# A change to a kernel

A Trainium2 kernel in Tile. Each change is traced through the code before it is run; then its result is given, and at the end why.

## The inputs

From the reference program:

~~~python
D_MODEL = 1024
BATCH = 1
SEQ = 512
DEPTH = 1
EPS = 1e-6
NEG_INF = -1e30
FORCE_SCORE = 1e4
N_BRANCH = 3
GMLP_WIDTH = 1024
GMLP_GROUPS = 4
GMLP_GROUP_DIM = GMLP_WIDTH // GMLP_GROUPS
GMLP_CHUNK = 128
NSA_HEADS = 16
NSA_KV_GROUPS = 4
NSA_HEAD_DIM = 64
NSA_HPG = NSA_HEADS // NSA_KV_GROUPS
NSA_Q_WIDTH = NSA_HEADS * NSA_HEAD_DIM
NSA_KV_WIDTH = NSA_KV_GROUPS * NSA_HEAD_DIM
CMP_BLOCK = 32
CMP_STRIDE = 16
CMP_HIDDEN = 256
SEL_BLOCK = 64
SEL_TOP_N = 16
WINDOW = 512
NSA_Q_CHUNK = 64
RNN_WIDTH = 1024
RNN_HEADS = 16
RNN_HEAD_DIM = RNN_WIDTH // RNN_HEADS
CONV_WIDTH = 4
LRU_C = 8.0
D_FF = -(-8 * D_MODEL // (3 * 256)) * 256
IN_SPLITS = (GMLP_WIDTH, GMLP_WIDTH, NSA_Q_WIDTH, 6 * NSA_KV_WIDTH, N_BRANCH * NSA_HEADS, RNN_WIDTH, RNN_WIDTH, N_BRANCH * D_MODEL)
D_IN = sum(IN_SPLITS)
kernel_name = "hybrid_gmlp_nsa_rglru_block"
~~~

The reference program's inputs, by name, type and shape:

~~~text
x: float32 [1, 512, 1024]
g_pre_mix: float32 [1, 1024]
g_post_mix: float32 [1, 1024]
g_pre_ffn: float32 [1, 1024]
g_post_ffn: float32 [1, 1024]
w_in: float32 [1, 1024, 9776]
gmlp_ln_g: float32 [1, 1024]
gmlp_ln_b: float32 [1, 1024]
gmlp_ws: float32 [1, 4, 128, 128]
gmlp_bs: float32 [1, 4, 128]
nsa_pe_k: float32 [1, 32, 64]
nsa_pe_v: float32 [1, 32, 64]
nsa_wk1: float32 [1, 2048, 256]
nsa_wk2: float32 [1, 256, 64]
nsa_wv1: float32 [1, 2048, 256]
nsa_wv2: float32 [1, 256, 64]
rnn_conv_w: float32 [1, 4, 1024]
rnn_conv_b: float32 [1, 1024]
rnn_wa: float32 [1, 16, 64, 64]
rnn_ba: float32 [1, 1024]
rnn_wx: float32 [1, 16, 64, 64]
rnn_bx: float32 [1, 1024]
rnn_lam: float32 [1, 1024]
w_br_a: float32 [1, 1024, 1024]
w_br_b: float32 [1, 1024, 1024]
w_br_c: float32 [1, 1024, 1024]
w_o: float32 [1, 1024, 1024]
w_ffn_in: float32 [1, 1024, 5632]
w_ffn_out: float32 [1, 2816, 1024]
~~~

## The kernel

This version passes the check below. Parts that the changes do not touch are left out, as marked.

~~~python
from contextlib import ExitStack, nullcontext
import concourse.bass as bass
import concourse.tile as tile
from concourse import mybir
from concourse._compat import with_exitstack
import concourse._compat as _compat
def _quiet(msg, *args, **kwargs):
    pass
_compat.warn_once_per_call_stack = _quiet
_compat.log.warn_once_per_call_stack = _quiet
try:
    import concourse.bass as _b
    _b.log.warn_once_per_call_stack = _quiet
except Exception:
    pass
F32 = mybir.dt.float32
F32R = mybir.dt.float32r
I32 = mybir.dt.int32
AF = mybir.ActivationFunctionType
OP = mybir.AluOpType
PSUM = bass.MemoryType.PSUM
S = 512
D = 1024
NK = 8
G = 4
NCMP = 31
NFF = 22
EPS = 1e-6
GELU_K = 0.044715
GELU_C = 0.7978845608028654
V_PRE, V_POST, V_PREF, V_POSTF, V_LNG, V_LNB = 0, 8, 16, 24, 32, 40
V_CW, V_CB, V_BA, V_BX, V_LAM = 48, 80, 88, 96, 104
NVEC = 112
T_XR, T_U, T_CMP, T_QKV, T_MG = 0, 16, 24, 28, 40
OUT_SHAPE = (S, D)
@with_exitstack
def hybrid_block(ctx: ExitStack, tc: tile.TileContext, A, out):
    nc = tc.nc
    V, SC, GP, PE, SY = nc.vector, nc.scalar, nc.gpsimd, nc.tensor, nc.sync
    const = ctx.enter_context(tc.tile_pool(name="const", bufs=1))
    mid = ctx.enter_context(tc.tile_pool(name="mid", bufs=1))
    stage = ctx.enter_context(tc.tile_pool(name="stage", bufs=2))
    merge = ctx.enter_context(tc.tile_pool(name="merge", bufs=1))
    wts = ctx.enter_context(tc.tile_pool(name="wts", bufs=2))
    big = ctx.enter_context(tc.tile_pool(name="big", bufs=1))
    early = tc.tile_pool(name="early", bufs=1)
    shared = early.__enter__()
    phase = [None]
    TAGS = {"h": 4, "y": 4, "m": 2}
    PHASES = ({"slab": 3, "wab": 2, "vt": 2, "xc": 1}, {"q": 2, "k": 1, "v": 1, "P": 2, "yb": 2, "mask": 1}, {"mo": 4, "x": 2, "gb": 1, "f": 1, "w2": 1})
    BANKS = [{"mm": 6, "tr": 2}, {"mm": 3, "sc": 2, "tr": 2, "o": 1}, {"mm": 6, "tr": 2}]
    psum = [None, None, None]
    def next_banks(i):
        if psum[0]:
            psum[0].__exit__(None, None, None)
        psum[0] = tc.tile_pool(name=f"psum{i}", bufs=1, space=PSUM, reuse_waits="tile")
        psum[1:] = psum[0].__enter__(), BANKS[i]
    def next_phase(i):
        if phase[0]:
            phase[0].__exit__(None, None, None)
        if i == 2:
            early.__exit__(None, None, None)
        phase[0] = tc.tile_pool(name=f"phase{i}", bufs=1, reuse_waits="tile")
        pool = phase[0].__enter__()
        for t in PHASES[i]:
            phase_pool[t] = (pool, PHASES[i][t])
    phase_pool = {}
    cnt = [0]
    def nm(s):
        cnt[0] += 1
        return f"{s}_{cnt[0]}"
    def slab(name, dt=F32, tag="slab", shape=(4, S)):
        pool, bufs = (merge if tag == "m" else big, TAGS[tag]) if tag in TAGS else phase_pool[tag]
        return pool.tile([128, *shape], dt, tag=tag, name=nm(name), bufs=bufs)
    def row(name, dt=F32, tag="row"):
        return mid.tile([128, S], dt, tag=tag, name=nm(name), bufs={"row": 6, "q32": 2, "tg": 2}[tag])
    def bank(tag):
        return psum[1].tile([128, S], F32, tag=tag, name=nm(tag), bufs=psum[2][tag])
    class Pair:
        def __init__(self, name, dt=F32, tag="slab"):
            self.t = [slab(name, dt, tag) for _ in range(2)]
        def __getitem__(self, k):
            return self.t[k // 4][:, k % 4, :]
    def f32(ap):
        return ap.bitcast(F32)
    def split(src, hi, lo, lo_eng=None):
        res["hi"] = SC.activation(hi, src, AF.Copy)
        e = lo_eng or V
        if e is GP:
            GP.tensor_sub(lo, src, f32(hi))
        else:
            res["lo"] = V.tensor_sub(lo, src, f32(hi))
    res = {}
    wlist = []
    def w_in(*tiles):
        wlist.extend((A["w_in"][t], None) for t in tiles)
    wlist += [(A["w_v"][i], None) for i in range(8)]
    w_in(T_CMP, *range(T_XR, T_XR + 8, 2))
    wlist.append((A["w_gate"], "gate"))
    w_in(*range(T_XR + 1, T_XR + 8, 2), T_CMP + 1, *range(T_XR + 8, T_XR + 16, 2), *range(T_XR + 9, T_XR + 16, 2),
         T_CMP + 2, T_CMP + 3)
    w_in(T_MG + 16, T_MG + 17)
    for j in range(8):
        wlist.append((A["w_br"][2, j], None))
        if j < 6:
            w_in(T_MG + 18 + j)
    w_in(*range(T_U, T_U + 8), *range(T_QKV, T_QKV + 3))
    wlist += [(A["w_vp"][0, i], None) for i in range(2)]
    FILL = (3, 2, 3, 8)
    fill = []
    for j in range(8):
        fill += [(A["w_in"][T_MG + j], None), (A["w_br"][0, j], None)]
    for g in range(G):
        wlist += fill[:FILL[g]]
        fill = fill[FILL[g]:]
        if g < G - 1:
            w_in(*range(T_QKV + 3 * g + 3, T_QKV + 3 * g + 6))
        if g == 1:
            wlist += [(A["w_vp"][1, i], None) for i in range(2)]
    w_in(T_MG + 8, T_MG + 9)
    for j in range(8):
        wlist.append((A["w_br"][1, j], None))
        if j < 6:
            w_in(T_MG + 10 + j)
    wlist += [(A["w_o"][k], t) for k, t in enumerate(["h"] * 4 + ["f"] + ["m"] * 2 + [None])]
    HEAD, LASTV = 2, 2
    wlist += [(A["w_fi"][i], "h" if i < 4 else None) for i in range(2 * HEAD)]
    W0 = len(wlist) - 2 * HEAD
    wlimit = [len(wlist)]
    NQ, NP = 4, NFF // 2
    NS = 2 * NQ
    fo = {}
    for n in (1, 2, 5, 6, 3, 7, 4):
        if n == 4:
            wlist += [(A["w_fo"][NP + i], None) for i in range(NS, NP)]
        wlist += [((n, q), None) for q in range(NQ)]
    wlist += [(A["w_fo"][i], None) for i in range(NS, NP)]
    wready = {}
    wnext = [0]
    wfirst = []
    def wload(upto):
        while wnext[0] < min(upto, wlimit[0]):
            i = wnext[0]
            ap, tag = wlist[i]
            if isinstance(ap, tuple):
                hi = wts.tile([128, 1024], F32R, tag="hi", name=nm("hi"), bufs=3)
                lo = wts.tile([128, 1024], F32R, tag="lo", name=nm("lo"), bufs=3)
                fo["prep"](*ap, hi, lo)
                wready[i] = (hi, lo)
                wnext[0] += 1
                continue
            raw = stage.tile([128, 1024], F32, tag="raw", name=nm("raw"), bufs=2)
            parts = [slice(0, 512), slice(512, 1024)] if i == 0 else [slice(0, 1024)]
            for n, p in enumerate(parts):
                (SC if i == n == 0 else SY).dma_start(raw[:, p], ap[:, p])
                if i == 0:
                    x_in(n + 1)
            if tag == "gate":
                hi = lo = wts.tile([128, 1024], F32R, tag="hi", name=nm("hi"), bufs=3)
                SC.activation(hi, raw, AF.Copy)
                r, h = (t.rearrange("p (k m) -> p k m", m=128)[:, :, 64:] for t in (raw, hi))
                V.tensor_sub(h, r, f32(h))
                wready[i] = (hi, lo)
                wnext[0] += 1
                continue
            if tag:
                u = slab("u", F32R, tag, (2, 1024))
                hi, lo = u[:, 0], u[:, 1]
            else:
                hi = wts.tile([128, 1024], F32R, tag="hi", name=nm("hi"), bufs=3)
                lo = wts.tile([128, 1024], F32R, tag="lo", name=nm("lo"), bufs=3)
            todo = [(raw[:, p], hi[:, p], lo[:, p], V) for p in parts]
            if i == 0:
                wfirst.extend(todo)
            else:
                split(*todo[0])
            wready[i] = (hi, lo)
            wnext[0] += 1
    wcur = [0]
    def unit():
        i = wcur[0]
        wcur[0] += 1
        wload(i + 3)
        return wready.pop(i)
    def passes(ps, hi, lo, xh, xl, m=128, n0=0, n1=S):
        t = 0
        for k in range(NK):
            for w, x in ((hi, xh), (hi, xl), (lo, xh)):
                res["mm"] = PE.matmul(ps[:m, n0:n1], w[:, k * 128:k * 128 + m], x[k][:, n0:n1], start=(t == 0),
                          stop=(t == 3 * NK - 1))
                t += 1
                if t % 6 == 0 and t < 3 * NK:
                    yield
    def matrix(ps, xh, xl, m=128):
        hi, lo = unit()
        yield from passes(ps, hi, lo, xh, xl, m)
    next_phase(0)
    next_banks(0)
    def const0(shape, name):
        return phase_pool["slab"][0].tile(shape, F32, name=name, bufs=1)
    xt = Pair("xt", tag="m")
    def x_in(k):
        SY.dma_start(xt[k], A["xT"][:, k, :])
    x_in(0)
    vec = const0([128, NVEC], "vec")
    SY.dma_start(vec, A["vec"])
    wload(1)
    ones = const0([128, 128], "ones")
    V.memset(ones, 1.0)
    warm = const.tile([128, 1], F32, name="warm")
    V.memset(warm, 0.0)
    SC.activation(warm, warm, AF.Exp)
    ident = const.tile([128, 128], F32, name="ident")
    GP.memset(ident, 0.0)
    GP.affine_select(ident, ident, pattern=[[-1, 128]], compare_op=OP.not_equal, fill=1.0,
                     base=0, channel_multiplier=1)
    cmask = shared.tile([128, 4, 32], F32, name="cmask")
    GP.memset(cmask, 0.0)
    GP.affine_select(cmask, cmask, pattern=[[128, 4], [-16, 32]], compare_op=OP.is_ge,
                     fill=-1e30, base=-31, channel_multiplier=1)
    V.memset(cmask[:, :, 31:32], -1e30)
    seen = const.tile([128, 1], F32, name="seen")
    GP.memset(seen, 1.0)
    GP.affine_select(seen, seen, pattern=[[0, 1]], compare_op=OP.is_ge, fill=0.0, base=-31,
                     channel_multiplier=1)
    def rsqrt(dst, src, n, scale, eps):
        a = const.tile([128, 8], F32, tag="rs_a", name=nm("rs_a"), bufs=2)[:, :n]
        ib = const.tile([128, 8], I32, tag="rs_i", name=nm("rs_i"), bufs=2)[:, :n]
        t = const.tile([128, 8], F32, tag="rs_t", name=nm("rs_t"), bufs=2)[:, :n]
        V.tensor_scalar(a, src, scale, eps, op0=OP.mult, op1=OP.add)
        V.tensor_scalar(ib, a.bitcast(I32), 1, None, op0=OP.logical_shift_right)
        V.tensor_scalar(dst.bitcast(I32), ib, -1.0, float(0x5F3759DF), op0=OP.mult, op1=OP.add)
        for _ in range(3):
            V.tensor_mul(t, dst, dst)
            V.scalar_tensor_tensor(t, t, -0.5, a, op0=OP.mult, op1=OP.mult)
            V.scalar_tensor_tensor(dst, t, 1.5, dst, op0=OP.add, op1=OP.mult)
    def rsqrt2(dst, src, n, under=None):
        a = const.tile([128, 8], F32, tag="rs_a", name=nm("rs_a"), bufs=2)[:, :n]
        t = const.tile([128, 8], F32, tag="rs_t", name=nm("rs_t"), bufs=2)
# ... lines 240 to 250 left out
    def spread(ps, col):
        for c in range(4):
            PE.matmul(ps[:, c * 128:(c + 1) * 128], col[:, c:c + 1].to_broadcast([128, 128]), ident,
                      start=True, stop=True)
# ... lines 255 to 259 left out
    def scaled(k):
        g = vec[:, V_PRE + k:V_PRE + k + 1]
        SC.activation(gh[k], xt[k], AF.Copy, scale=g)
        V.scalar_tensor_tensor(gl[k], xt[k], g, f32(gh[k]), op0=OP.mult, op1=OP.subtract)
    x_in(3)
    for k in range(2):
        scaled(k)
        split(*wfirst.pop(0))
    wload(2)
    for k in range(4, NK):
# ... lines 270 to 272 left out
    wload(3)
    xr = [slab("xrow", shape=(2, D)) for _ in range(2)]
    SY.dma_start(xr[0], A["x"][:, 0:2, :])
    wload(4)
    SY.dma_start(xr[1], A["x"][:, 2:4, :])
    for k in range(4, NK):
        scaled(k)
    ssx = const.tile([128, 4], F32, name="ssx")
    rstd = const.tile([128, 4], F32, name="rstd")
    rmul = const.tile([128, 3, 4], F32, name="rmul")
    rbs = row("rbs")
    half = const0([128, 3, 8], "half")
    def norm():
# ... lines 286 to 303 left out
        for k in range(NK):
            t = row("h32")
            V.scalar_tensor_tensor(t, xt[k], vec[:, V_PRE + k:V_PRE + k + 1], rbs, op0=OP.mult, op1=OP.mult)
            split(t, hh[k], hl[k])
            yield
        V.tensor_scalar(half[:, 0], vec[:, V_BX:V_BX + 8], 0.5, None, op0=OP.mult)
# ... lines 310 to 337 left out
    def gelu2(x, dst, c=None):
        s = row("gs")
        SC.activation(s, x, AF.Square, scale=GELU_K ** 0.5 if c is None else rmul[:, 0, c:c + 1])
        V.scalar_tensor_tensor(s, s, 1.0, x, op0=OP.add, op1=OP.mult)
        SC.activation(s, s, AF.Tanh, scale=GELU_C if c is None else rmul[:, 1, c:c + 1])
        V.scalar_tensor_tensor(dst, s, 1.0, x, op0=OP.add, op1=OP.mult)
    wab = {}
    def load_wab():
        raw = slab("wabr", shape=(2, NK, 128))
        SY.dma_start(raw, A["wab"])
        hi = slab("wabh", F32R, "wab", (2, NK, 128))
        lo = slab("wabl", F32R, "wab", (2, NK, 128))
        wab["hi"], wab["lo"] = hi, lo
        for _ in range(4):
            yield
        for k in range(0, NK, 2):
            split(raw[:, :, k:k + 2], hi[:, :, k:k + 2], lo[:, :, k:k + 2])
            yield
    yc = {}
# ... lines 357 to 364 left out
        def cw(w):
            return vec[:, V_CW + 8 * w + k:V_CW + 8 * w + k + 1]
# ... lines 367 to 404 left out
    def rg_tile(b, c):
        ps = bank("mm")
        yield from matrix(ps, hh, hl)
        gelu2(ps, rec[b]["GG"][:, c, :])
        rec[b]["gelu"] = c + 1
    def rec_out(b):
        yc["h", b], yc["l", b] = slab("ych", F32R, "y"), slab("ycl", F32R, "y")
        for c in range(4):
            while rec[b].get("gelu", 0) <= c:
                yield
            y = row("yc32")
            V.tensor_mul(y, rec[b]["TI"][:, c, :], rec[b]["GG"][:, c, :])
            split(y, yc["h", b][:, c, :], yc["l", b][:, c, :])
            yield
# ... lines 419 to 424 left out
        GP.affine_select(wsT, wsT, pattern=[[0, G], [1, 128]], compare_op=OP.is_ge, fill=0.0,
                         base=0, channel_multiplier=-1)
# ... lines 427 to 437 left out
        def product(c, i, kk, t, hi, lo):
            k = 2 * i + kk
            x, w = ((gh, hi), (gl, hi), (gh, lo))[t]
            res["mm"] = PE.matmul(b[c], x[k][:, c * 128:(c + 1) * 128], w[:, kk * 512:kk * 512 + 512],
                                  start=(k == 0 and t == 0), stop=(k == NK - 1 and t == 2))
# ... lines 443 to 464 left out
    def v_norm():
        st = const0([128, 4, 2, 6], "bnst")
        ag = const.tile([128, 4, 2], F32, name="bnag")
        sd = const.tile([128, 2, 4], F32, name="bnsd")
# ... lines 469 to 483 left out
    def u_tile(j):
# ... lines 485 to 496 left out
        cb = shared.tile([128, 1, 128], F32, tag="cb", name=nm("cb"), bufs=2)
# ... lines 498 to 507 left out
    gates = shared.tile([128, 4, 64], F32, name="gates")
    kcb = shared.tile([128, G, 64], F32, name="kcb")
    vch = shared.tile([128, S], F32R, name="vch")
    vcl = shared.tile([128, S], F32R, name="vcl")
# ... lines 512 to 532 left out
    def cmp_tile(i):
# ... lines 534 to 537 left out
        X = comp[kv]
# ... lines 539 to 551 left out
    def compress(kv):
# ... lines 553 to 555 left out
        w2 = const0([128, 2, 64], nm("cw2"))
# ... lines 557 to 559 left out
        X = [slab("x1", shape=(G, 8, 32)), comp[kv]]
# ... lines 561 to 580 left out
        V.scalar_tensor_tensor(t, t, 1.0, pv, op0=OP.add, op1=OP.mult)
        SC.activation(t, t, AF.Tanh, scale=GELU_C)
        V.scalar_tensor_tensor(h, t, 1.0, pv, op0=OP.add, op1=OP.mult)
# ... lines 584 to 611 left out
    at = {}
    done = set()
    yb = {}
    def q_tile(g, p):
        if p == 0:
            at[g] = dict(q=slab("q", F32R, "q"), q32=[None, None])
        Q = at[g]["q"]
# ... lines 619 to 629 left out
    def k_tile(g):
        K = slab("K", F32R, "k", (2, 2, S))
        at[g]["k"] = K
        ps = bank("mm")
        yield from matrix(ps, hh, hl)
        for br in range(2):
            src = ps[64 * br:64 * br + 64]
            for h in range(2):
                SC.activation(K[64 * h:64 * h + 64, 0, br, :], src, AF.Copy)
            for h in range(2):
                V.tensor_sub(K[64 * h:64 * h + 64, 1, br, :], src, f32(K[64 * br:64 * br + 64, 0, br, :]))
        yield
    def v_pair(n):
        us = [unit() for _ in range(2)]
        bs = [bank("mm") for _ in range(2)]
        for c in range(4):
# ... lines 646 to 654 left out
            if c == 1:
                while n == 1 and 1 not in done:
                    yield
                VV = slab("V", F32R, "v", (4, 2, 2, 2, 64))
# ... lines 659 to 665 left out
    def cmp_attn(g):
# ... lines 667 to 674 left out
        P = row("pc").rearrange("p (a h n) -> p a h n", a=4, h=4)
        P3 = P.rearrange("p a h n -> p (a h) n")
        st = mid.tile([128, 2, 4, 4], F32, tag="pcst", name=nm("pcst"), bufs=2)
# ... lines 678 to 681 left out
        V.tensor_reduce(s0, P3, axis=mybir.AxisListType.X, op=OP.max)
# ... lines 683 to 686 left out
        V.tensor_reduce(s0, P3, axis=mybir.AxisListType.X, op=OP.add)
# ... lines 688 to 694 left out
        PT = [row("pct", F32R) for _ in range(2)]
# ... lines 696 to 707 left out
    class Unit:
        po = {}
        def __init__(self, g, a, brs):
            self.g, self.a, self.brs, self.n = g, a, brs, 128 * (a + 1)
            self.blocks = [(br, kt) for br in brs for kt in range(a + 1)]
            self.pt = {}
        def part(self, j, br):
            o = self.brs.index(br) * self.n
            return self.T[:, j, o:o + self.n]
        def scores(self, j):
            g, a, n, brs = self.g, self.a, self.n, self.brs
            w = len(brs)
            if j == 0:
                self.T = slab("P", tag="P")
                self.st = mid.tile([128, 3, 4, w], F32, tag="ast", name=nm("ast"), bufs=3)
# ... lines 723 to 746 left out
        def turn(self, br, kt):
            pt = bank("tr")
            for j in range(4):
                PE.transpose(pt[:, j * 128:(j + 1) * 128], self.part(j, br)[:, kt * 128:(kt + 1) * 128], ident)
            ph, pl = row("ph", F32R), row("pl", F32R)
            split(pt, ph, pl)
            self.pt[br, kt] = ph, pl
        def values(self, br, kt):
# ... lines 755 to 759 left out
            for t, x in enumerate((ph, pl)):
                PE.matmul(po, VV[:, kt, g % 2, br].rearrange("p i d -> p (i d)"), x,
                          start=(br == 0 and kt == 0 and t == 0), stop=(br == 1 and kt == a and t == 1))
            if br == 1 and kt == a:
                o = Unit.po.pop((g, a)).rearrange("p (c r q) -> p c r q", c=2, r=2)
                for r in range(2):
# ... lines 766 to 769 left out
    def mask_in():
        mask[0] = slab("mask", tag="mask", shape=(S,))
        GP.memset(mask[0], 0.0)
        GP.affine_select(mask[0][:, 384:], mask[0][:, 384:], pattern=[[-1, 128]], compare_op=OP.is_ge,
                         fill=-1e30, base=0, channel_multiplier=1)
    def attention(fills):
        slot = [0]
        LAG_T, LAG_V, LAG_C, LAG_K = 3, 3, 4, 3
        def steps(g, slots):
            units = [Unit(g, 0, (0, 1)), Unit(g, 1, (0, 1))] + [Unit(g, a, (br,)) for a in range(2, 4) for br in range(2)]
            SQ = [(n, j) for n in range(len(units)) for j in range(4)]
            TQ = [(n, b) for n, u in enumerate(units) for b in u.blocks]
            VQ = list(TQ)
# ... lines 783 to 786 left out
            while SQ or TQ or VQ:
# ... lines 788 to 791 left out
                while room > 0:
                    if VQ and tslot.get(VQ[0], 1e9) + LAG_V <= t and g in cmp_done:
                        n, b = VQ.pop(0)
                        units[n].values(*b)
                        c = 0.43
                    elif TQ and sdone.get(TQ[0][0], 1e9) + LAG_T <= t and len(TQ) + 3 > len(VQ):
                        n, b = TQ.pop(0)
                        units[n].turn(*b)
# ... lines 800 to 802 left out
                        c = 0.41
                    elif SQ and ns < 2 and (SQ[0][0] < 2 or SQ[0][0] - 2 in tdone):
                        n, j = SQ.pop(0)
                        ns += 1
# ... lines 807 to 818 left out
        def cmp_step():
            wait[0] += 1
            if wait[0] % LAG_C == 0:
                next(nxt[0], None)
        def compressed(g):
            yield from cmp_attn(g)
            cmp_done.add(g)
        for g, fill in enumerate(fills):
# ... lines 827 to 830 left out
            for kind, gen in fill:
                while kind == "k" and more:
                    more = next(body, False)
                    slot[0] += 1
                    cmp_step()
                for _ in gen:
                    slot[0] += 1
                    age += 1
                    cmp_step()
                    if age > LAG_K and next(body, None) is None:
                        more = False
                        done.add(g)
# ... lines 843 to 851 left out
    def yb_split(tile, k0, k1):
        if k0 == 0:
            yb["h"], yb["l"] = Pair("ybh", F32R, "y"), Pair("ybl", F32R, "y")
        ks = list(range(k0, k1))
        for w in tile:
            if ks:
                k = ks.pop(0)
                split(yb["y"][k], yb["h"][k], yb["l"][k])
            yield w
        for k in ks:
            split(yb["y"][k], yb["h"][k], yb["l"][k])
    mg = {}
    def gate_part(b, j):
        ps = bank("mm")
        yield from matrix(ps, hh, hl)
        t = row("tg", tag="tg")
        mg[b, j] = t
        res["tanh"] = SC.activation(t, ps, AF.Tanh, scale=0.5)
    def branch_part(b, j, y):
        ps = bank("mm")
        yield from matrix(ps, y["h"], y["l"])
        if "m" not in mg:
            mg["m"] = Pair("merged", tag="m")
        t = mg.pop((b, j))
# ... lines 876 to 878 left out
        else:
            V.scalar_tensor_tensor(t, t, 1.0, ps, op0=OP.add, op1=OP.mult)
            V.tensor_add(m, m, t)
            if b == "b":
                if j == 0:
                    mg["h"], mg["l"] = Pair("mh", F32R, "mo"), Pair("ml", F32R, "mo")
                split(m, mg["h"][j], mg["l"][j])
    def rows_in():
        gb = slab("gb", tag="gb", shape=(2, D))
        res["gb"] = gb
        SC.dma_start(gb[:, 0], bass.AP(tensor=A["grow"].tensor, offset=A["grow"].offset, ap=[[0, 128], [1, D]]))
# ... lines 890 to 892 left out
        V.tensor_scalar(gb[:, 1], gb[:, 1], -0.5, None, op0=OP.mult)
        xs = [slab("xr", tag="x", shape=(2, D)) for _ in range(2)]
        for i in range(2):
            SC.dma_start(xs[i], A["x"][:, 2 * i:2 * i + 2, :])
        res["x"] = [xs[c // 2][:, c % 2, :] for c in range(4)]
        res["ss"] = const.tile([128, 4, 4], F32, name="ss")
# ... lines 899 to 901 left out
    def wo_pass(c0):
# ... lines 903 to 906 left out
        for k in range(NK):
# ... lines 908 to 910 left out
            for c in (c0, c0 + 1):
                q = slice(c * 128, (c + 1) * 128)
                for f in range(2):
                    fs = slice(f * 512, f * 512 + 512)
                    for t, (x, w) in enumerate(((mg["h"], hi), (mg["h"], lo), (mg["l"], hi))):
                        res["mm"] = PE.matmul(b[c, f], x[k][:, q], w[:, fs], start=(k == 0 and t == 0),
                                  stop=(k == NK - 1 and t == 2))
                yield
        res["wo", c0] = b
    ff = {"h": {}, "l": {}, "r": []}
    def wo_norm(c0):
# ... lines 922 to 950 left out
        for f in range(2):
            for c in cs:
                n = row("xn")
                fs = slice(f * 512, f * 512 + 512)
                res["xn"] = V.scalar_tensor_tensor(n, res["x"][c][:, fs], ss[:, 3, c:c + 1], gb[:, 1, fs],
                                       op0=OP.mult, op1=OP.mult)
                pt = res.pop("pt", None) or bank("tr")
# ... lines 958 to 960 left out
                q = slice(c * 128, (c + 1) * 128)
                if c == c0 and f == 0:
                    ff["x", c0 // 2] = slab("xf", tag="m" if c0 else "f", shape=(2, 4, 256))
                t = ff["x", c0 // 2][:, f, :, (c - c0) * 128:(c - c0) * 128 + 128]
                SC.activation(t, pt.rearrange("p (k t) -> p k t", k=4), AF.Copy)
                split(t, res["fh"].t[f][:, :, q], res["fl"].t[f][:, :, q])
                if c0 == 0:
                    res["fhi"] = res["hi"]
                yield 1
                if c0 and (c, f) == (c0, 1):
                    yield 1
    def f_raw(j):
        if j % 4 == 0:
            ff["t"] = ff["slab", j // 4] = (ff["f0"] if j == 0 else slab("f", tag=["f", "gb"][j // 4 - 1]) if j < 12 else
                       ff["hf"][j // 4 - 3] if j < 20 else ff["raw"][1].rearrange("p u (a n) -> p (u a) n", n=S))
        ff["r"].append(ff["t"][:, j % 4, :])
        return ff["r"][j]
    def ffn_out(j, pg, pu):
        s = row("silu")
        res["silu"] = SC.activation(s, pg, AF.Silu)
        V.tensor_mul(f_raw(j), s, pu)
    def f_split(i):
        t = slab("fs", F32R, "w2" if i == NS else "y", (2, 2, S))
        for j in range(2):
            ff["h"][2 * i + j], ff["l"][2 * i + j] = t[:, j, 0, :], t[:, j, 1, :]
            split(ff["r"][2 * i + j], t[:, j, 0, :], t[:, j, 1, :])
    def ffn_head(n):
        us, bs = [], []
        for i in range(2 * n):
            us.append(unit())
            bs.append(bank("mm"))
            yield from passes(bs[i], *us[i], res["fh"], res["fl"], n1=256)
            yield
        z, y = ff["zy"] = bank("mm")[:, :256], bank("mm")
        yield from product_parts(z, n, "a11", 11)
        yield from product_parts(y[:, :256], n, "a12", 21)
        for j in range(n):
            for k0 in range(0, NK, 4):
                for i in (2 * j, 2 * j + 1):
                    hi, lo = us[i]
                    for k in range(k0, k0 + 4):
                        for t, (w, x) in enumerate(((hi, res["fh"]), (hi, res["fl"]), (lo, res["fh"]))):
                            PE.matmul(bs[i][:, 256:], w[:, k * 128:k * 128 + 128], x[k][:, 256:], start=(k == t == 0),
                                      stop=(k == NK - 1 and t == 2))
                        if k % 2:
                            yield
            ffn_out(j, bs[2 * j], bs[2 * j + 1])
    def tokens():
        x1, x2 = ff["x", 0], ff["x", 1]
        b11, b21, b12, b22 = (x.rearrange("p h k t -> p h (k t)")[:, i] for x in (x1, x2) for i in range(2))
        src = {1: b11, 2: b22, 3: b12, 4: b21}
        t = {n: slab("t", F32R, "mo", (2, 4, 256)) for n in (1, 2, 3, 4)}
        ff["b"].update({n: (t[n][:, 0], t[n][:, 1]) for n in t})
        def make(n):
            if n == 1:
                V.tensor_sub(b11, b11, b12)
            elif n == 3:
                V.scalar_tensor_tensor(b12, b12, -1.0, b22, op0=OP.mult, op1=OP.subtract)
            elif n == 2:
                V.tensor_sub(b22, b22, b11)
            else:
                V.tensor_sub(b21, b21, b22)
        def halve(n):
            split(src[n], *(t[n].rearrange("p i k t -> p i (k t)")[:, i] for i in range(2)))
        return make, halve
    def first_weights():
        ff["raw"] = [slab("rawp", tag="w2", shape=(2, 1024))]
        pair_load(HEAD)
        for _ in range(9):
            yield
        w = [tuple(wts.tile([128, 1024], F32R, tag=t, name=nm(t), bufs=3) for t in ("hi", "lo")) for _ in range(3)]
        ff["ring"] = w
        ff["prep"] = pair_prep(HEAD)
        for _ in range(4):
            next(ff["prep"])
            yield
    def last_weights():
        for _ in range(4):
            yield
        with tc.issue_after(res["xr"].ins), tc.issue_after(res["root0"].ins):
            next(ff["prep"], None)
        yield
        while ("x", 1) not in ff:
            yield
        ff["f0"] = slab("f", tag="m")
        yield
    def begin_pairs():
        make, halve = tokens()
        make(1)
        yield 1
        halve(1)
        yield 1
        pair_buffers()
# ... lines 1054 to 1056 left out
        yield 1
        halve(2)
        yield 1
        halve(3)
        make(4)
        ff["raw"].append(slab("rawp", tag="m", shape=(2, 1024)))
        pair_load(HEAD + 1)
        yield 1
        yield 1
        halve(4)
        yield 1
    wa = {}
    def pair_buffers():
        first = slab("f", tag="h")
        ff["unit"] = [slab("u", F32R, "h", (2, 1024)) for _ in range(2)]
        ff["hf"] = [first, slab("f", tag="h")]
        ff["ring"] += [(u[:, 0], u[:, 1]) for u in ff["unit"]]
    def pair_load(j):
        if HEAD <= j < NFF:
            SY.dma_start(ff["raw"][(j - HEAD) % 2], A["w_fi"][2 * j:2 * j + 2].rearrange("u p n -> p u n"))
    def pair_prep(j):
        if j >= NFF:
            return
        raw = ff["raw"][(j - HEAD) % 2]
        r4 = raw.rearrange("p u (h n) -> p (u h) n", h=2)
        a11, a12, a21, a22 = (r4[:, i] for i in range(4))
        g = [ff["ring"][(3 * (j - HEAD) + i) % 5] for i in range(3)]
        w = wa[j] = {}
        def halves(u, *names):
            for i, n in enumerate(names):
                w[n] = tuple(t[:, 512 * i:512 * i + 512] for t in u)
        split(raw[:, 0], *g[0])
        halves(g[0], "a11", "a12")
        s13 = stage.tile([128, 1024], F32, tag="raw", name=nm("s13"), bufs=2)
        V.tensor_tensor(s13.rearrange("p (i n) -> p i n", i=2), r4[:, 0:4:3], a21[:, None, :].to_broadcast([128, 2, 512]),
                        op=OP.subtract)
        yield
        split(s13, *g[1])
        halves(g[1], "s3", "s1")
        yield
        w["a22"] = row("a22h", F32R, "tg"), row("a22l", F32R, "q32")
        split(a22, *w["a22"])
        V.tensor_add(a21, s13[:, 512:], a11)
        yield
        V.tensor_sub(a22, a12, a21)
        yield
        split(raw[:, 1], *g[2])
        halves(g[2], "s2", "s4")
        pair_load(j + 2)
        yield
    def product_parts(ps, j, a, b, start=True):
        (hi, lo), (xh, xl) = wa[j][a], ff["b"][b]
        for k in range(4):
            for t, (w, x) in enumerate(((hi, xh), (hi, xl), (lo, xh))):
                res["mm"] = PE.matmul(ps, w[:, k * 128:k * 128 + 128], x[:, k], start=(start and k == t == 0),
                                      stop=(k == 3 and t == 2), skip_group_check=True)
            if k % 2:
                yield
    def pairs():
        def product(*a):
            for _ in product_parts(*a):
                pass
        def last(j):
            z, r1, r2 = wa[j]["z"], wa[j]["r1"], wa[j]["r2"]
            product(z, j, "a22", 4, False)
            SC.activation(r2[:, :256], z, AF.Copy)
            V.tensor_mul(f_raw(j), r1, r2)
            del wa[j]
        for j in range(HEAD, NFF):
            prep = pair_prep(j + 1)
            z, y = ff["zy"] if j == HEAD else (bank("mm")[:, :256], bank("mm"))
            r1, r3 = row("r1"), row("r3")
            if j > HEAD:
                product(z, j, "a11", 11)
            SC.activation(r1[:, :256], z, AF.Copy)
            yield
            product(y[:, 256:], j, "s1", 1, j > HEAD)
            SC.activation(r3[:, :256], y[:, 256:], AF.Copy)
            if j == NFF - 1:
                down_load(0)
            next(prep, None)
            yield
            if j > HEAD:
                last(j - 1)
            next(prep, None)
            yield
            product(z, j, "s2", 2, False)
            SC.activation(r1[:, 256:], z, AF.Copy)
            if j == NFF - 1:
                down_load(1)
            next(prep, None)
            yield
            if j > HEAD:
                product(y[:, :256], j, "a12", 21, False)
            next(prep, None)
            yield
            product(y[:, 256:], j, "s4", 22, False)
            V.tensor_add(r1, y, r1)
            res["silu"] = SC.activation(r1, r1, AF.Silu)
            next(prep, None)
            yield
            r2 = row("r2")
            product(z, j, "s3", 3, False)
            SC.activation(r2[:, 256:], z, AF.Copy)
            V.tensor_add(r2[:, 256:], r2[:, 256:], r3[:, :256])
            wa[j].update(z=z, r1=r1, r2=r2)
            next(prep, None)
            yield
            if j >= NFF - NQ:
                fo_sum("s1", j - NFF + NQ)
                fo_sum("s3", j - NFF + NQ)
        wlimit[0] = len(wlist)
        wload(2 * HEAD + W0 + 1)
        ff["last"] = last
        yield
    def fo_rows(k, h, q):
        w = A["w_fo"][NP * h + 2 * q:NP * h + 2 * q + 2].rearrange("u p n -> p u n")
        return w[:, :, 512 * k:512 * k + 512]
    def down_load(m):
        t = slab("bs", tag="mo", shape=(2, 2, S))
        for i in range(2):
            q = 2 * (m % 2) + i
            fo["c" if m < 2 else "d", q] = t[:, i]
            SY.dma_start(t[:, i], fo_rows(m // 2, m // 2, q))
    def down_begin():
        s1 = slab("fs1", tag="w2", shape=(NQ, 2, 256))
        for q in range(NQ):
            f = ff["slab", q]
            for i in range(2):
                for h in range(2):
                    fo[f"a{h + 1}{i + 1}", q] = f[:, i:4:2, 256 * h:256 * h + 256]
            fo["s1", q] = s1[:, q]
        fo["n"] = 0
        fo["a"] = {}
        def prep(n, q, hi, lo):
            a, b, after = {1: ("a11", "c", (0, 1)), 2: ("a12", None, None), 5: ("s1", "c", (1, 1)),
                           6: ("a11", "c", (1, 0)), 3: ("a12", "d", (0, 1)), 7: ("a21", "d", None),
                           4: ("a22", "c", None)}[n]
            e = (2, 3, 0, 1)[fo["n"] % 4]
            fo["n"] += 1
            if b:
                src = fo[b, q]
            else:
                src = stage.tile([128, 2, S], F32, tag="raw", name=nm("raw"), bufs=2)
                SY.dma_start(src, fo_rows(1, 0, q))
            split(src, *(t.rearrange("p (i n) -> p i n", i=2) for t in (hi, lo)))
            if after:
                GP.dma_start(src, fo_rows(*after, q), accum_op=OP.add)
            u = ff["unit"][e // 2][:, e % 2].rearrange("p (l i t) -> p l i t", l=2, i=2)
            fo["a"][n, q] = u[:, 0], u[:, 1]
            split(fo[a, q], u[:, 0], u[:, 1])
        fo["prep"] = prep
    def fo_sum(name, q):
        if "prep" not in fo:
            down_begin()
        d, x, y, op = {"s1": ("s1", "a21", "a22", OP.subtract), "s3": ("a21", "a11", "a21", OP.subtract),
                       "s2": ("a11", "s1", "a11", OP.subtract), "s4": ("a12", "a12", "a11", OP.add)}[name]
        V.tensor_tensor(fo[d, q], fo[x, q], fo[y, q], op=op)
    def down():
        w, x, z = ([bank(t) for _ in range(2)] for t in ("tr", "mm", "mm"))
        y = []
        s1, s5 = [row("s1", tag="tg") for _ in range(2)], [row("s5", tag="q32") for _ in range(2)]
        late = slab("late", tag="y")
        s12, res["gf"] = ([late[:, i + m] for m in range(2)] for i in (0, 2))
        begun = set()
        with tc.issue_after(res["silu"].ins):
            SC.activation(warm, warm, AF.Sqrt)
        def mac(ps, *ops):
            for i, (a, b) in enumerate(ops):
                PE.matmul(ps, a, b, start=id(ps) not in begun, stop=i == len(ops) - 1, skip_group_check=True)
                begun.add(id(ps))
        def block(h, c, i, hi, lo):
            ps = {(0, 0): y, (0, 1): w, (1, 0): z, (1, 1): x}[c // 2, h][c % 2]
            q = slice(c * 128, (c + 1) * 128)
            for kk in range(2):
                ah, al = ff["h"][2 * i + kk][:, q], ff["l"][2 * i + kk][:, q]
                bh, bl = (t[:, kk * 512:kk * 512 + 512] for t in (hi, lo))
                mac(ps, (ah, bh), (ah, bl), (al, bh))
        def product(n, q):
            ps = {1: z, 6: z, 7: z, 4: z, 2: y, 5: w, 3: w}[n]
            bh, bl = unit()
            ah, al = fo["a"].pop((n, q))
            for i in range(2):
                f = slice(512 * i, 512 * i + 512)
                for m in range(2):
                    t = slice(128 * m, 128 * m + 128)
                    mac(ps[m], (ah[:, i, t], bh[:, f]), (ah[:, i, t], bl[:, f]), (al[:, i, t], bh[:, f]))
        def plain(h, i):
            u = unit()
            for c in range(4):
                block(h, c, i, *u)
        def close(h, c):
            ss = res["ss"]
            if "y" not in res:
                res["y"] = Pair("yo", tag="mo")
            yo = res["y"].t[h][:, c, :]
            ps, s = {(0, 0): (y, s1), (0, 1): (w, s12), (1, 0): (z, None), (1, 1): (x, s5)}[c // 2, h]
            j = row("junk")
            if s:
                V.tensor_add(yo, ps[c % 2], s[c % 2])
                SC.activation(j, yo, AF.Square, accum_out=ss[:, h, c:c + 1])
                V.tensor_mul(yo, yo, res["gf"][h])
            else:
                SC.activation(j, ps[c % 2], AF.Square, accum_out=ss[:, h, c:c + 1])
                V.tensor_mul(yo, ps[c % 2], res["gf"][h])
            if h == 1:
                V.tensor_scalar(ss[:, 3, c:c + 1], ss[:, 1, c:c + 1], 1.0 / D, EPS, op0=OP.mult, op1=OP.add)
                return
            t = const.tile([128, 3], F32, tag="cl", name=nm("cl"), bufs=2)
            root, a, u = (t[:, i:i + 1] for i in range(3))
            r = ss[:, 2, c:c + 1]
            SC.activation(root, ss[:, 0, c:c + 1], AF.Sqrt, scale=1.0 / D, bias=ss[:, 3, c:c + 1])
            V.tensor_scalar(a, ss[:, 0, c:c + 1], 1.0 / D, ss[:, 3, c:c + 1], op0=OP.mult, op1=OP.add)
            V.reciprocal(r, root)
            V.scalar_tensor_tensor(u, r, a, r, op0=OP.mult, op1=OP.mult)
            V.scalar_tensor_tensor(r, u, -3.0, r, op0=OP.add, op1=OP.mult)
            cut = [(0, 0, 512), (1, 0, 512)] if c < 3 else [(0, 0, 512), (1, 0, 256), (1, 256, 512)]
            for n, (i, lo, hi) in enumerate(cut):
                yo = res["y"].t[i][:, c, lo:hi]
                fs = slice(i * 512 + lo, i * 512 + hi)
                V.scalar_tensor_tensor(yo, yo, r, res["x"][c][:, fs], op0=OP.mult, op1=OP.add)
                (SC if n == 1 else SY).dma_start(out[c * 128:(c + 1) * 128, fs], yo)
        def products(n, *work):
            work = list(work)
            for q in range(NQ):
                product(n, q)
                for f in work[-(-q * len(work) // NQ):-(-(q + 1) * len(work) // NQ)]:
                    f[0](*f[1:])
        def sums(name):
            return [(fo_sum, name, q) for q in range(NQ)]
        def vector(i):
            SC.dma_start(res["gf"][i], bass.AP(tensor=A["grow"].tensor, offset=A["grow"].offset + 2 * D + 512 * i,
                                               ap=[[0, 128], [1, 512]]))
        def halve(i):
            V.tensor_scalar(res["gf"][i], res["gf"][i], -0.5, None, op0=OP.mult)
        def bridge():
            ff["last"](NFF - 1)
            y.extend(bank("mm") for _ in range(2))
        products(1, (bridge,))
        for m in range(2):
            SC.activation(s1[m], z[m], AF.Copy)
        products(2, *sums("s2"))
        products(5, (down_load, 2), *sums("s4"), (down_load, 3))
        for m in range(2):
            SC.activation(s5[m], w[m], AF.Copy)
        products(6, (f_split, NS), (vector, 0), (f_split, NS + 1), (vector, 1))
        for m in range(2):
            SC.activation(s12[m], z[m], AF.Copy, scale=-1.0)
        products(3, (f_split, NS + 2))
        products(7, (halve, 0), (halve, 1))
        for m in range(2):
            V.tensor_sub(s5[m], s5[m], z[m])
        for i in range(NS, NP):
            plain(1, i)
        for c in range(4):
            close(1, c)
        products(4)
        us = [unit() for _ in range(NS, NP)]
        for c in range(4):
            for i, u in enumerate(us):
                block(0, c, NS + i, *u)
            close(0, c)
    def run(main, side=None, rate=1.0):
        credit = 0.0
        late = []
        for m in main:
            for w in m:
                for x in late:
                    x[0] -= 1
                if late and late[0][0] <= 0:
                    if next(late[0][1], 0) == 0:
                        late.pop(0)
                if w:
                    late.append([w, m])
                    break
                credit += rate
                while side is not None and credit >= 1.0:
                    credit -= 1.0
                    if next(side, 0) == 0:
                        side = None
            credit += rate
        for _, m in late:
            for _ in m:
                pass
        if side is not None:
            for _ in side:
                pass
    def seq(*gens):
        for g in gens:
            for _ in g:
                yield 1
    def both(a, b):
        for _ in a:
            next(b, None)
            yield 1
        for _ in b:
            yield 1
    def four(tile, b):
        return [tile(b, c) for c in range(4)]
    def qkv(g):
        return [q_tile(g, 0), q_tile(g, 1), k_tile(g)] + ([v_pair(g // 2)] if g % 2 == 0 else [])
    def branch(b, y, j0=0, j1=8):
        r = []
        for j in range(j0, j1):
            r += [gate_part(b, j), branch_part(b, j, y)]
        return r
    def ahead_of(b, y):
        return [x for j in range(8) for x in [branch_part(b, j, y)] + ([gate_part(b, j + 2)] if j < 6 else [])]
    run([v_half(0), v_half(1), cmp_tile(0)], seq(norm(), load_wab()))
    run(four(xr_tile, 0) + [gate_tile()])
# ... lines 1367 to 1379 left out
    for g in range(G):
        fills.append(fill[:FILL[g]])
        fill = fill[FILL[g]:]
        if g < G - 1:
# ... lines 1384 to 1401 left out
def _tiles(w):
    k, n = w.shape
    return w.reshape(k // 128, 128, n // 128, 128).transpose(2, 1, 0, 3)
def _cols(v):
    return v.reshape(-1, 128).T
def _layout(inp):
    import numpy as np
# ... lines 1409 to 1419 left out
    w = f["w_in"]
    u, v, q, kv, ng, xr, rg, mgate = np.split(w, np.cumsum([1024, 1024, 1024, 1536, 48, 1024, 1024]), axis=1)
    kc, vc, ks, vs, kw, vw = np.split(kv, 6, axis=1)
    parts = []
    for c in range(8):
        parts += [xr[:, 128 * c:128 * c + 128], rg[:, 128 * c:128 * c + 128]]
    parts += [u, kc, vc]
    for g in range(G):
        s = slice(64 * g, 64 * g + 64)
        parts += [q[:, 256 * g:256 * g + 256], ks[:, s], kw[:, s]]
    parts.append(mgate)
    a["w_in"] = _tiles(np.concatenate(parts, axis=1)).reshape(-1, 128, 1024)
    vp = np.stack([vs.reshape(D, G, 64), vw.reshape(D, G, 64)], axis=2)
# ... lines 1433 to 1439 left out
    fi = _tiles(f["w_ffn_in"])
    a["w_fi"] = np.stack([fi[:NFF], fi[NFF:]], axis=1).reshape(2 * NFF, 128, 1024)
    a["w_fo"] = f["w_ffn_out"].reshape(11, 2, 128, 2, 512).transpose(3, 0, 2, 1, 4).reshape(22, 128, 1024)
    a["grow"] = np.stack([f[n] for n in ("g_post_mix", "g_pre_ffn", "g_post_ffn")])
    wab = np.zeros((128, 2, NK, 128), w.dtype)
# ... lines 1445 to 1449 left out
    a["wsT"] = f["gmlp_ws"].transpose(2, 0, 1)
    a["bs"] = np.broadcast_to(f["gmlp_bs"][None], (128, G, 128))
    a["cw1"] = np.stack([f[n].reshape(16, 128, 256).transpose(1, 0, 2) for n in ("nsa_wk1", "nsa_wv1")])
    a["cw2"] = np.stack([f[n].reshape(2, 128, 64).transpose(1, 0, 2) for n in ("nsa_wk2", "nsa_wv2")])
    pes = []
    for n in ("nsa_pe_k", "nsa_pe_v"):
        pt = f[n].T
        pes.append(np.concatenate([pt, np.roll(pt, -1, axis=1)], axis=0))
    a["cpe"] = np.stack(pes)
    return {k: np.ascontiguousarray(v) for k, v in a.items()}
def kernel(**inputs):
    import numpy as _np
# ... lines 1462 to 1466 left out
    for name, a in arrays.items():
        feed[f"in_{name}"] = a
        aps[name] = nc.dram_tensor(f"in_{name}", a.shape, mybir.dt.from_np(a.dtype), kind="ExternalInput").ap()
    out = nc.dram_tensor("out", (S, D), F32, kind="ExternalOutput").ap()
    with tile.TileContext(nc) as tc:
        hybrid_block(tc, aps, out)
    r = _run(nc, [feed], core_ids=[0])
    return r.results[0]["out"][None]
~~~

## The check

Each version is built for the chip and then run in the instruction-level simulator with its race detector on. The run must end, and the outputs must be finite and agree with the reference within bounds. A version can fail by a data race, a semaphore race, a deadlock, NaN or inf, wrong values, a read of memory that it has not written, or a refusal by the build. The simulator fills memory that was never written with NaN and refuses most reads of bytes that still belong to an earlier tile. Tile gives a tile its slot at its first write; tiles of one tag take their slots in the order in which the code first writes them, while other ready work may be reordered; a deadlock over slots is found when the kernel is built. The race detector takes semaphore waits and drains, with what follows from them, as order. Queue order serves between TensorE's matmuls and transposes, except in the row-tile case below; on another engine it does not order a compute instruction's write after an earlier compute instruction's read, whatever the distance. It also counts as data races, when nothing orders them, two engines on one PSUM bank and 32-partition quadrant, reads included; two matmuls from different row tiles of one tiling mode into one bank and quadrant; and two Pool instructions in which different Q7 cores both read or both write the same 16 partitions, the cores being counted from each operand's start partition. A wait on an engine's compute instruction covers its earlier compute instructions. Most reads of SBUF or PSUM bytes last written under another tensor's name are refused, padding included.

## Change 1, to the kernel above

~~~diff
--- before.py
+++ after.py
@@ -130,9 +130,9 @@
     NQ, NP = 4, NFF // 2
     NS = 2 * NQ
     fo = {}
-    for n in (1, 2, 5, 6, 3, 7, 4):
-        if n == 4:
-            wlist += [(A["w_fo"][NP + i], None) for i in range(NS, NP)]
+    for n in (1, 2, 5, 3, 6, 7, 4):
+        if n in (6, 7, 4):
+            wlist.append((A["w_fo"][NP + NS + (6, 7, 4).index(n)], None))
         wlist += [((n, q), None) for q in range(NQ)]
     wlist += [(A["w_fo"][i], None) for i in range(NS, NP)]
     wready = {}
@@ -980,7 +980,7 @@
         res["silu"] = SC.activation(s, pg, AF.Silu)
         V.tensor_mul(f_raw(j), s, pu)
     def f_split(i):
-        t = slab("fs", F32R, "w2" if i == NS else "y", (2, 2, S))
+        t = slab("fs", F32R, "mo" if i == NP - 1 else "y", (2, 2, S))
         for j in range(2):
             ff["h"][2 * i + j], ff["l"][2 * i + j] = t[:, j, 0, :], t[:, j, 1, :]
             split(ff["r"][2 * i + j], t[:, j, 0, :], t[:, j, 1, :])
@@ -1126,14 +1126,18 @@
             prep = pair_prep(j + 1)
             z, y = ff["zy"] if j == HEAD else (bank("mm")[:, :256], bank("mm"))
             r1, r3 = row("r1"), row("r3")
+            if j == NFF - 2:
+                down_load("c", 0, "w2")
             if j > HEAD:
                 product(z, j, "a11", 11)
+            if j == NFF - 1:
+                down_load("c", 2, "y")
             SC.activation(r1[:, :256], z, AF.Copy)
             yield
             product(y[:, 256:], j, "s1", 1, j > HEAD)
             SC.activation(r3[:, :256], y[:, 256:], AF.Copy)
             if j == NFF - 1:
-                down_load(0)
+                down_load("b", 0, "mo")
             next(prep, None)
             yield
             if j > HEAD:
@@ -1143,7 +1147,7 @@
             product(z, j, "s2", 2, False)
             SC.activation(r1[:, 256:], z, AF.Copy)
             if j == NFF - 1:
-                down_load(1)
+                down_load("b", 2, "mo")
             next(prep, None)
             yield
             if j > HEAD:
@@ -1162,9 +1166,7 @@
             wa[j].update(z=z, r1=r1, r2=r2)
             next(prep, None)
             yield
-            if j >= NFF - NQ:
-                fo_sum("s1", j - NFF + NQ)
-                fo_sum("s3", j - NFF + NQ)
+        down_begin()
         wlimit[0] = len(wlist)
         wload(2 * HEAD + W0 + 1)
         ff["last"] = last
@@ -1172,14 +1174,16 @@
     def fo_rows(k, h, q):
         w = A["w_fo"][NP * h + 2 * q:NP * h + 2 * q + 2].rearrange("u p n -> p u n")
         return w[:, :, 512 * k:512 * k + 512]
-    def down_load(m):
-        t = slab("bs", tag="mo", shape=(2, 2, S))
+    def down_load(name, q, tag):
+        t = slab("bs", tag=tag, shape=(2, 2, S))
+        k, h = {"c": (0, 0), "b": (1, 0), "d": (1, 1)}[name]
         for i in range(2):
-            q = 2 * (m % 2) + i
-            fo["c" if m < 2 else "d", q] = t[:, i]
-            SY.dma_start(t[:, i], fo_rows(m // 2, m // 2, q))
+            fo[name, q + i] = t[:, i]
+            (GP if name == "d" else SY).dma_start(t[:, i], fo_rows(k, h, q + i))
+    def down_add(name, q, k, h):
+        GP.dma_start(fo[name, q], fo_rows(k, h, q), accum_op=OP.add)
     def down_begin():
-        s1 = slab("fs1", tag="w2", shape=(NQ, 2, 256))
+        s1 = slab("fs1", tag="y", shape=(NQ, 2, 256))
         for q in range(NQ):
             f = ff["slab", q]
             for i in range(2):
@@ -1189,28 +1193,24 @@
         fo["n"] = 0
         fo["a"] = {}
         def prep(n, q, hi, lo):
-            a, b, after = {1: ("a11", "c", (0, 1)), 2: ("a12", None, None), 5: ("s1", "c", (1, 1)),
+            a, b, after = {1: ("a11", "c", (0, 1)), 2: ("a12", "b", None), 5: ("s1", "c", (1, 1)),
                            6: ("a11", "c", (1, 0)), 3: ("a12", "d", (0, 1)), 7: ("a21", "d", None),
                            4: ("a22", "c", None)}[n]
             e = (2, 3, 0, 1)[fo["n"] % 4]
             fo["n"] += 1
-            if b:
-                src = fo[b, q]
-            else:
-                src = stage.tile([128, 2, S], F32, tag="raw", name=nm("raw"), bufs=2)
-                SY.dma_start(src, fo_rows(1, 0, q))
-            split(src, *(t.rearrange("p (i n) -> p i n", i=2) for t in (hi, lo)))
+            split(fo[b, q], *(t.rearrange("p (i n) -> p i n", i=2) for t in (hi, lo)))
             if after:
-                GP.dma_start(src, fo_rows(*after, q), accum_op=OP.add)
+                down_add(b, q, *after)
             u = ff["unit"][e // 2][:, e % 2].rearrange("p (l i t) -> p l i t", l=2, i=2)
             fo["a"][n, q] = u[:, 0], u[:, 1]
             split(fo[a, q], u[:, 0], u[:, 1])
         fo["prep"] = prep
     def fo_sum(name, q):
-        if "prep" not in fo:
-            down_begin()
-        d, x, y, op = {"s1": ("s1", "a21", "a22", OP.subtract), "s3": ("a21", "a11", "a21", OP.subtract),
-                       "s2": ("a11", "s1", "a11", OP.subtract), "s4": ("a12", "a12", "a11", OP.add)}[name]
+        if name == "s3":
+            V.scalar_tensor_tensor(fo["a21", q], fo["a22", q], -1.0, fo["a11", q], op0=OP.mult, op1=OP.subtract)
+            return
+        d, x, y, op = {"s1": ("s1", "a21", "a22", OP.subtract), "s2": ("a11", "s1", "a11", OP.subtract),
+                       "s4": ("a12", "a12", "a11", OP.add)}[name]
         V.tensor_tensor(fo[d, q], fo[x, q], fo[y, q], op=op)
     def down():
         w, x, z = ([bank(t) for _ in range(2)] for t in ("tr", "mm", "mm"))
@@ -1292,25 +1292,26 @@
         def bridge():
             ff["last"](NFF - 1)
             y.extend(bank("mm") for _ in range(2))
-        products(1, (bridge,))
+        products(1, (bridge,), *sums("s1"))
         for m in range(2):
             SC.activation(s1[m], z[m], AF.Copy)
+        for q in (0, 2):
+            down_load("d", q, "mo")
         products(2, *sums("s2"))
-        products(5, (down_load, 2), *sums("s4"), (down_load, 3))
+        products(5, *sums("s4"))
         for m in range(2):
             SC.activation(s5[m], w[m], AF.Copy)
-        products(6, (f_split, NS), (vector, 0), (f_split, NS + 1), (vector, 1))
+        products(3, (f_split, NS), (vector, 0), (vector, 1), *sums("s3"))
+        plain(1, NS)
+        products(6, (f_split, NS + 1), (halve, 0), (halve, 1), (f_split, NS + 2))
         for m in range(2):
             SC.activation(s12[m], z[m], AF.Copy, scale=-1.0)
-        products(3, (f_split, NS + 2))
-        products(7, (halve, 0), (halve, 1))
+        plain(1, NS + 1)
+        products(7)
         for m in range(2):
             V.tensor_sub(s5[m], s5[m], z[m])
-        for i in range(NS, NP):
-            plain(1, i)
-        for c in range(4):
-            close(1, c)
-        products(4)
+        plain(1, NS + 2)
+        products(4, *((close, 1, c) for c in range(4)))
         us = [unit() for _ in range(NS, NP)]
         for c in range(4):
             for i, u in enumerate(us):
~~~

### Trace

1. Diff by hunk:
   - wlist order becomes 1,2,5,3,6,7,4, with one `w_fo[19..21]` ahead of each of 6, 7 and 4.
   - `f_split` puts tile 10 in "mo" and the rest in "y".
   - `pairs` loads c0 into "w2" at j=20, c2 into "y" at j=21, and b0, b2 into "mo" at j=21; `down_begin()` moves to its end.
   - `down_load` takes a name and a tag; "d" goes through GP. `down_add` is new.
   - fs1 moves from "w2" to "y".
   - `prep(2)` reads `fo["b", q]` in place of a stage tile.
   - s3 becomes a `scalar_tensor_tensor`.
   - `down` reorders products, sums, splits, plain blocks and closes.

2. Does the wlist order match `unit()`? The list gives (1,·),(2,·),(5,·),(3,·), fo[19], (6,·), fo[20], (7,·), fo[21], (4,·), fo[8..10], with NP+NS = 19. `down` consumes products 1, 2, 5, 3, `plain(1,8)`, 6, `plain(1,9)`, 7, `plain(1,10)`, 4, then three units. `plain(1,i)` wants `w_fo[11+i]`, which is 19, 20, 21. These agree item by item.

3. Slot "w2" (1 buffer): is `raw[0]` finished when c0 takes it at the head of j=20? `raw[0]` serves even j, the last being `pair_prep(20)`, which runs in iteration 19. That generator has five yields and the loop calls `next(prep` six times, so its reads are all earlier in the code. `pair_load(22)` does nothing. `f_raw` for j>=20 uses `raw[1]`. The write of c0 waits only on work already written; c0 then stays until `prep(4,1)`. No later tile asks for "w2".

4. Slot "y" (4 buffers), in order of first writes:
   - c2, by DMA at j=21.
   - fs1, at the first s1 sum in `products(1)`.
   - fs8, first work item of `products(3)`.
   - late, at `vector(0)`.
   - fs9, in `products(6)`.

   That is five tiles for four slots. Which one is released for fs9? c2 lives until `prep(4,3)`, and late and fs8 to the end. fs1 is read by s2 in `products(2)` and by `prep(5,q)`. With `wload(i + 3)`, `prep(5,3)` runs at product (5,1). Every fs1 reader precedes `products(6)` in the code, so fs9 gets its slot with no cycle. Earlier "y" tenants on the printed lines, the yc and yb tiles, feed only the branch matmuls, long before.

5. Slot "mo" (4 buffers): the four `tokens` tiles precede.
   - b0 is loaded after `product(y[:, 256:], j, "s1", 1` at j=21, the last use of t[1].
   - b2 is loaded after `"s2", 2`, the last use of t[2].
   - t[3] ends at `"s3", 3` of j=21, t[4] at `last(21)` in `bridge`.
   - d0 and d2 are loaded after `products(1)`, hence after `bridge`.

   fs10 in `products(6)` needs a fifth slot: b is read only by `prep(2,q)`, the last at product (2,1), so b0 and b2 are free. yo[1], first written by `close(1,0)` in `products(4)`, takes the other b slot. yo[0], in `close(0,·)`, takes a d slot, whose last readers are `prep(7,·)`. Each release comes from earlier code.

6. Are the keys present in time? `prep(1,0)` runs from `wload(2 * HEAD + W0 + 1)`, right after `down_begin()` sets `fo["prep"]`. `fo["c",0..3]` exist by j=21. `prep(2,0)` runs at product (1,2), with b present since j=21. `prep(3,0)` runs at product (5,2), with d present since the end of `products(1)`. `ff["slab", q]` for q=0..3 was set at j=0, 4, 8, 12.

7. Is the arithmetic kept? c accumulates b11, +b12 after 1, +b22 after 5, +b21 after 6; the sequence 1,5,6,4 is unchanged. d is b22 for 3, then +b12 for 7. b is `fo_rows(1,0,q)`, the same rows that the stage tile had.
   The old s3 was a11 - a21 with the original a11. Now a11 holds s2 = s1 - a11 = a21 - a22 - a11. The new form gives -a22 - a21 + a22 + a11 = a11 - a21. Equal, apart from rounding.

8. Could a prep read an operand before its sum?
   - s1: five work items over four q give bridge and s1(0) at q=0, then s1(1), s1(2), s1(3). `prep(5,0)` comes at (2,2). In time.
   - s2(q) comes after product (2,q), when every `prep(1,q)` has read the old a11. `prep(6,0)` comes at (3,3).
   - s4(0) comes after (5,0) and `prep(3,0)` at (5,2); s4(1) after (5,1), `prep(3,1)` at (5,3). `prep(2,3)`, reading the old a12, came at (2,1).
   - s3 falls in `products(3)`, with `prep(7,0)` at (6,3). s1 has read the old a21 by then.

   All are in code order, and Tile makes the semaphores for such dependences.

9. PSUM: z holds 1, is copied to s1, gets 6, is copied to s12, gets 7, is subtracted from s5, gets 4. Between products 6 and the s12 copy nothing else enters z, since `plain(1,·)` writes w and x. s5 copies w after 5 and before 3. `close(1,c)` reads w and x while PE works on z: other banks. The Trainium skill's PSUM page says that two engines on one bank and quadrant at once are an error; the tiles here each hold a whole bank. The first-write order z, y, w, x is unchanged. `close(1,c)` follows `plain(1,10)` and the s5 update.

10. Splits and gains: `f_split(8)` precedes `plain(1,8)`; f_split 9 and 10, in `products(6)`, precede `plain(1,9)` and `plain(1,10)`. r[21] is written in `bridge`. `vector` runs in `products(3)`, `halve` in `products(6)`, and gf is read in `close`. Correct.

11. Accumulating DMAs: the DMA page says that accumulate needs the GpSimd queue, and that the earlier access must be waited for. `down_add` uses GP, and the target's load and split reads are tracked accesses of the same tile. The plain GP loads of d are legal. In s3, VectorE takes two SBUF inputs, both starting at partition 0.

12. hi/lo (3 buffers) and the four `ff["unit"]` quarters: at most three units are live by the lookahead, and plain units use no quarter. The `stage` pool loses users.

13. Weighing: the riskiest new access is fs9 as fifth tenant of "y"; `prep(5,q)` and the s2 sums, all written before `products(6)`, close it by freeing fs1. Next is s3 after s2, closed by the algebra. The lines left out (part of begin_pairs, values and others) could hold further users of these tags. The forecast is a pass.

Verdict before the run: it passes the check (chance of passing: 88 in 100).

### Result

The version passed the check. It also gave the right result on a Trainium2 chip.

## Why change 1 passed

A near version deadlocked:

~~~text
DeadlockException: Deadlock detected!
Tile bs_1339_9029 (needed by I-9030, InstDMACopy from kernel.py::1184) is waiting for a slot of tag 'w2' of pool 'phase2' (bufs=1); all of that tag's slots are held by fs1_1229_7547.
Tile raw_1424_9798 (needed by I-9799, InstDMACopy from kernel.py::155) is waiting for a slot of tag 'raw' of pool 'stage' (bufs=2); all of that tag's slots are held by raw_1400_9575, raw_1413_9693.
Tile fs_1410_9668 (needed by I-9669, InstActivation from kernel.py::87) is waiting for a slot of tag 'mo' of pool 'phase2' (bufs=4); all of that tag's slots are held by bs_1349_9173, bs_1350_9203, bs_1377_9365, bs_1378_9368.
[cut]
~~~

From that version to this one (the hunks that bear on the fault; 3 others are left out):

~~~diff
--- before.py
+++ after.py
@@ -1167,7 +1167,5 @@
             next(prep, None)
             yield
-            q = (j - 6) // 4
-            if q >= 0 and j % 4 in (2, 3):
-                fo_sum(("s1", "s3")[j % 4 - 2], q)
+        down_begin()
         wlimit[0] = len(wlist)
         wload(2 * HEAD + W0 + 1)
@@ -1186,6 +1184,11 @@
         GP.dma_start(fo[name, q], fo_rows(k, h, q), accum_op=OP.add)
     def down_begin():
-        s1 = slab("fs1", tag="w2", shape=(NQ, 2, 256))
-        fo["s1"] = s1
+        s1 = slab("fs1", tag="y", shape=(NQ, 2, 256))
+        for q in range(NQ):
+            f = ff["slab", q]
+            for i in range(2):
+                for h in range(2):
+                    fo[f"a{h + 1}{i + 1}", q] = f[:, i:4:2, 256 * h:256 * h + 256]
+            fo["s1", q] = s1[:, q]
         fo["n"] = 0
         fo["a"] = {}
~~~

The risky place is tag "w2", which `PHASES` gives one buffer. Here c0 takes it (`down_load("c", 0, "w2")` at j = 20), once `raw[0]` has had its last reads in `pair_prep(20)`. c0 must live until `prep(4,1)`. Nothing else may want that slot, and `s1 = slab("fs1", tag="y", shape=(NQ, 2, 256))` keeps fs1 out of it.

The near version had fs1 under "w2", first written by sums inside the pair loop, before c0. The message says so: `bs_1339_9029` waits for "w2", held by `fs1_1229_7547`; that this bs is c0 is likely. fs1 is read last by the "s2" sums and `prep(5,q)`. `prep(5,q)` splits s1 into the `ff["unit"]` quarter that `prep(1,q)` and `prep(2,q)` filled before it, so it must wait until products (1,q) and (2,q) have read that quarter. Product (1,0) needs the hi and lo that `prep(1,0)` splits from c0, so c0 waits for fs1 and fs1 for c0. The "raw" and "mo" lines are likely work stuck behind this.

Now fs1 sits in "y" from `products(1)`. The fifth "y" tile, fs9, comes only in `products(6)`, after every reader of fs1. The kernel before the change also had fs1 in "w2", but its c tiles were in "mo". The deciding rule, a tag's slots reused in first-write order, comes from the check's text and the message.

The trace in hindsight. The forecast was right. Step 3, with "No later tile asks for "w2"", and step 4, which frees fs1 before fs9, decided it; they close the place where the near version failed. Recounted: `prep(5,3)` runs at product (5,1), `prep(6,0)` at (3,3), `prep(7,0)` at (6,3), and five "y" tiles share four slots, as the trace says. The s3 algebra also holds. Step 13 ranks fs9 as the riskiest access rather than c0 against fs1 in "w2". The pass settles the doubts over other users of these tags in left-out lines.

To carry over. When a long-lived tile moves into a tag with one buffer, list every other tile of that tag and check, for each one first written before it, that its last reader does not depend on the new tile's data.
